# A change to a kernel

A Trainium2 kernel in Tile for eight cores. Each change is traced through the code before it is run; then its result is given, and at the end why.

## The inputs

From the reference program:

~~~python
D_MODEL = 2048
BATCH = 1
SEQ = 256
DEPTH = 2
N_EVEN = (DEPTH + 1) // 2
N_ODD = DEPTH // 2
EPS = 1e-6
D_FF = 4 * D_MODEL
GROUP_DIM = 128
D_A = D_MODEL // 2
D_B = D_MODEL - D_A
N_A_GROUPS = D_A // GROUP_DIM
CHUNK = 128
CONV_WIDTH = 31
D_AB_IN = 2 * D_A + 2 * D_B
N_HEADS = 16
Q_RANK = 512
KV_RANK = 512
NOPE_DIM = 128
ROPE_DIM = 64
V_DIM = 128
QK_DIM = NOPE_DIM + ROPE_DIM
D_MLA_IN = Q_RANK + KV_RANK + ROPE_DIM
ROPE_THETA = 10000.0
Q_BLOCK = 128
ATTN_SCALE = QK_DIM ** -0.5
kernel_name = "hybrid_sgu_conv_mla_adaln_trunk"
_drawn_inputs = setup_float32
def setup_float32(seed: int = 0) -> dict:
    key = jax.random.key(0)
    ks = jax.random.split(key, 32)
    f = jnp.float32
    nrm = lambda k, shp, sc: jax.random.normal(k, shp, f) * sc
    d = D_MODEL
    return {
        "x": nrm(ks[0], (BATCH, SEQ, d), 1.0),
        "c": nrm(ks[1], (BATCH, d), 1.0),
        "norm1_g": 1.0 + nrm(ks[2], (DEPTH, d), 0.02),
        "norm2_g": 1.0 + nrm(ks[3], (DEPTH, d), 0.02),
        "ada_w": nrm(ks[4], (DEPTH, d, 6 * d), 0.5 * d ** -0.5),
        "ada_b": nrm(ks[5], (DEPTH, 6 * d), 0.01),
        "mlp_w1": nrm(ks[6], (DEPTH, d, D_FF), d ** -0.5),
        "mlp_w2": nrm(ks[7], (DEPTH, D_FF, d), D_FF ** -0.5),
        "ab_w_in": nrm(ks[8], (N_EVEN, d, D_AB_IN), d ** -0.5),
        "sgu_norm_g": 1.0 + nrm(ks[9], (N_EVEN, N_A_GROUPS, GROUP_DIM), 0.02),
        "sgu_w": nrm(ks[10], (N_EVEN, N_A_GROUPS, CHUNK, CHUNK), CHUNK ** -0.5),
        "sgu_b": 1.0 + nrm(ks[11], (N_EVEN, N_A_GROUPS, CHUNK), 0.02),
        "conv_w": nrm(ks[12], (N_EVEN, CONV_WIDTH, D_B), CONV_WIDTH ** -0.5),
        "conv_b": nrm(ks[13], (N_EVEN, D_B), 0.01),
        "conv_ln_g": 1.0 + nrm(ks[14], (N_EVEN, D_B), 0.02),
        "conv_ln_b": nrm(ks[15], (N_EVEN, D_B), 0.01),
        "ab_w_out": nrm(ks[16], (N_EVEN, D_A + D_B, d), (D_A + D_B) ** -0.5),
        "mla_w_in": nrm(ks[17], (N_ODD, d, D_MLA_IN), d ** -0.5),
        "mla_q_norm_g": 1.0 + nrm(ks[18], (N_ODD, Q_RANK), 0.02),
        "mla_kv_norm_g": 1.0 + nrm(ks[19], (N_ODD, KV_RANK), 0.02),
        "mla_w_uq": nrm(ks[20], (N_ODD, Q_RANK, N_HEADS * QK_DIM), Q_RANK ** -0.5),
        "mla_w_ukv": nrm(ks[21], (N_ODD, KV_RANK, N_HEADS * (NOPE_DIM + V_DIM)), KV_RANK ** -0.5),
        "mla_q_head_g": 1.0 + nrm(ks[22], (N_ODD, QK_DIM), 0.02),
        "mla_k_head_g": 1.0 + nrm(ks[23], (N_ODD, QK_DIM), 0.02),
        "mla_w_out": nrm(ks[24], (N_ODD, N_HEADS * V_DIM, d), (N_HEADS * V_DIM) ** -0.5),
    }
def setup_float32(seed=0):
    import zlib
    import numpy as np
    out = dict(_drawn_inputs(seed))
    spreads = {}
    factors = {'norm1_g': 8.0,
     'norm2_g': 4.595,
     'sgu_norm_g': 24.179,
     'sgu_b': 8.0,
     'conv_b': 64.0,
     'conv_ln_g': 64.0,
     'conv_ln_b': 64.0,
     'mla_q_norm_g': 30.126,
     'mla_kv_norm_g': 34.966,
     'mla_q_head_g': 31.25,
     'mla_k_head_g': 27.158}
    for name, (base, spread) in spreads.items():
        noise = np.random.default_rng([zlib.crc32(name.encode()), seed]).standard_normal(out[name].shape)
        drawn = base * np.exp(spread * noise) if base else spread * noise
        out[name] = __import__('jax').numpy.asarray(drawn.astype(out[name].dtype))
    for name, factor in factors.items():
        out[name] = (out[name] * factor).astype(out[name].dtype)
    return out
def setup_inputs():
    return {k: jnp.asarray(v).astype(jnp.bfloat16) for k, v in setup_float32(0).items()}
~~~

## The kernel

This version passes the check below. Parts that the changes do not touch are left out, as marked.

~~~python
import numpy as np
import concourse.bass as bass
from concourse import mybir
T = ("core_a", "core_b", "hbm")
G = [list(range(8))]
F32 = mybir.dt.float32
F16 = mybir.dt.float16
BF = mybir.dt.bfloat16
FR = mybir.dt.float32r
AF = mybir.ActivationFunctionType
OP = mybir.AluOpType
AX = mybir.AxisListType
EPS = 1e-6
XS = 1.0 / 16.0
SCALE = 192 ** -0.5
ORDER = """
tab p p p a05 vec a11 g0 r0 r0 p p p p a10 sh1 p p g1 f0 f0 f0 f0 f0 w r1 r1 i0 f1 f1 i0 f1 f1 f1 w i0 i0 wr late w
b0 b0 b0 b0 i1 b0 w i1 b0 w i1 i1 a12 w b0 a14 w b0 b0 b0 b0 b0 b0 b1 b1 b1 b1 a13 sh2 w n0 n0 n0 b1 b1
d0 m0 m0 m0 m0 b1 b1 m0 m0 b1 b1 b1 b1 b1 m0 m0 n1 m0 n1 m0 n1 m0 m0 d1 m0
x0 q0 q0 q0 q0 m1 m1 m1 m1 m1 m1 m1 m1 m1 a15 x1 q0 q0 gb q0 q0 q0 q1 z0 q1 z0 q1 z0 q1 z0 q1 q1 z1 q1 q1 z1 q1 z1 z1
"""
CUTS = [13,13,44,46,48,49,82,92,93,95,99,103,145,145,145,145,145]
def input_shard_spec():
    return {
        "x": (None, None, T),
        "norm1_g": (None, T),
        "norm2_g": (None, T),
        "mlp_w1": (None, None, T),
        "mlp_w2": (None, T, None),
        "sgu_norm_g": (None, T, None),
        "sgu_w": (None, T, None, None),
        "sgu_b": (None, T, None),
        "conv_w": (None, None, T),
        "conv_b": (None, T),
        "conv_ln_g": (None, T),
        "conv_ln_b": (None, T),
        "mla_w_in": (None, T, None),
        "mla_w_uq": (None, None, T),
        "mla_w_ukv": (None, None, T),
        "mla_w_out": (None, T, None),
    }
def _rope_tables():
    inv = 10000.0 ** (-np.arange(0, 64, 2, dtype=np.float32) / np.float32(64))
    ang = np.arange(256, dtype=np.float32)[:, None] * inv.astype(np.float32)[None, :]
    co, si = np.cos(ang).astype(np.float32), np.sin(ang).astype(np.float32)
    return np.concatenate([co, co], 1), np.concatenate([-si, si], 1)
def kernel(tc, ins, outs):
    from contextlib import ExitStack
    with ExitStack() as es:
        _body(tc, ins, outs, es)
def _body(tc, ins, outs, es):
    nc = tc.nc
    ins = {k: v[tuple(slice(None) for _ in v.shape)] for k, v in ins.items()}
    out = outs[0]
    dve, act, pool, pe, sp = nc.vector, nc.scalar, nc.gpsimd, nc.tensor, nc.sync
    cpool = es.enter_context(tc.sbuf_pool(name="const", bufs=1))
    wp = es.enter_context(tc.sbuf_pool(name="wts", bufs=1))
    ap_ = es.enter_context(tc.sbuf_pool(name="acts", bufs=2))
    psp = es.enter_context(tc.psum_pool(name="psp", bufs=8))
    def acc(shape):
        return psp.tile(shape, F32, name="acc", tag="ps")
    def sm(shape, dt=F32):
        return psp.tile(shape, dt, name="sm", tag="ps")
    wdmas, plan, gates, cuts = [], [], [], list(CUTS)
    depth = {}
    def sync_on(d, other, why):
        tc.add_manual_dep(d.ins, other.ins.name,
                          mybir.DependencyInfo(mybir.DependencyClass.Sync, mybir.DependencyReason.DATA), reason=why)
    def wload(dst, src, q):
        d = sp.dma_start(out=dst, in_=src)
        if len(wdmas) >= q:
            sync_on(d, wdmas[-q], "bounded weight queue")
        while gates:
            sync_on(d, gates.pop(), "behind an exchange")
        wdmas.append(d)
    def emit(n):
        for _ in range(n):
            if plan:
                plan.pop(0)[1]()
    def need(key):
        while any(k == key for k, _ in plan):
            emit(1)
    def gate(ins_):
        gates.append(ins_)
        emit(cuts.pop(0) - len(wdmas))
    pid = sp.partition_id()
    pida = act.partition_id()
    cin = cpool.tile([128, 16], BF, name="cin")
    act.dma_start(out=cin[:], in_=ins["c"][0].rearrange("(p k) -> p k", k=16))
    xin = cpool.tile([128, 2, 256], BF, name="xin")
    act.dma_start(out=xin[:], in_=ins["x"][0].rearrange("(h t) f -> t h f", t=128))
    rowa = cpool.tile([32, 128], BF, name="rowa")
    act.dma_start(out=rowa[0:4, :], in_=ins["norm1_g"].rearrange("l (j p) -> (l j) p", p=128))
    act.dma_start(
        out=rowa[8:32, :],
        in_=ins["ada_b"].rearrange("l (c s) -> (l c) s", c=6)[:, bass.ds(pida * 256, 256)].rearrange(
            "a (j p) -> a j p", p=128))
    act.dma_start(out=rowa[4:8, :], in_=ins["norm2_g"].rearrange("l (j p) -> (l j) p", p=128))
    rowb = cpool.tile([35, 128], BF, name="rowb")
    rowc = cpool.tile([12, 128], BF, name="rowc")
    vc = cpool.tile([128, 13], F32, name="vc")
    sguw = cpool.tile([128, 128], BF, name="sguw")
    sgub = cpool.tile([128, 128], BF, name="sgub")
    co, si = _rope_tables()
    coT = nc.inline_tensor(np.ascontiguousarray(np.concatenate([co.T, co.T], 0)), name="rope_cos_t")
    siT = nc.inline_tensor(np.ascontiguousarray(np.concatenate([si.T, si.T], 0)), name="rope_sin_t")
    cos_t = cpool.tile([128, 256], F32, name="cos_t")
    sin_t = cpool.tile([128, 256], F32, name="sin_t")
    cos_f = cpool.tile([128, 2, 16], F32, name="cos_f")
    sin_f = cpool.tile([128, 2, 16], F32, name="sin_f")
    act.dma_start(out=cos_f[:], in_=coT[:, :].rearrange("p (h t) -> p h t", h=2)[:, :, bass.ds(pida * 16, 16)])
    act.dma_start(out=sin_f[:], in_=siT[:, :].rearrange("p (h t) -> p h t", h=2)[:, :, bass.ds(pida * 16, 16)])
    def small_loads_ab():
        pool.dma_start(out=rowb[0:31, :], in_=ins["conv_w"][0])
        pool.dma_start(out=rowb[31:32, :], in_=ins["sgu_norm_g"][0])
        pool.dma_start(out=rowb[32:33, :], in_=ins["conv_b"])
        pool.dma_start(out=rowb[33:34, :], in_=ins["conv_ln_g"])
        pool.dma_start(out=rowb[34:35, :], in_=ins["conv_ln_b"])
        pool.dma_start(out=sguw[:], in_=ins["sgu_w"][0, 0])
        pool.dma_start(out=sgub[:], in_=ins["sgu_b"][0].to_broadcast((128, 128)))
    def small_loads_mla():
        pool.dma_start(out=rowc[0:4, :], in_=ins["mla_q_norm_g"][0].rearrange("(m p) -> m p", p=128))
        pool.dma_start(out=rowc[4:8, :], in_=ins["mla_kv_norm_g"][0].rearrange("(m p) -> m p", p=128))
        pool.dma_start(out=rowc[8:9, 0:64], in_=ins["mla_k_head_g"][:, 128:192])
        pool.dma_start(out=rowc[8:9, 64:128], in_=ins["mla_k_head_g"][:, 128:192])
        pool.dma_start(out=rowc[9:10, :], in_=ins["mla_q_head_g"][:, 0:128])
        pool.dma_start(out=rowc[10:11, :], in_=ins["mla_k_head_g"][:, 0:128])
        pool.dma_start(out=rowc[11:12, 0:64], in_=ins["mla_q_head_g"][:, 128:192])
        pool.dma_start(out=rowc[11:12, 64:128], in_=ins["mla_q_head_g"][:, 128:192])
    tiles = {}
    def later(key, name, shape, tag, bufs, parts, q):
        n = parts(None)
        for i in range(n):
            def go(i=i):
                if i == 0:
                    tiles[key] = wp.tile(shape, BF, name=name, tag=tag, bufs=bufs)
                dst, src = parts(tiles[key], i)
                wload(dst, src, q)
            plan.append((key, go))
    def load_ada(l, c, q=3):
        src = ins["ada_w"][l].rearrange("(p k) f -> p k f", k=16)
        def parts(t, i=None):
            if t is None:
                return 4
            return t[:, 4 * i:4 * i + 4, :], src[:, 4 * i:4 * i + 4, bass.ds(pid * 256 + c * 2048, 256)]
        later(("ada", l, c), "ada", [128, 16, 256], "ada", 4, parts, q)
    diag2 = [wp.tile([128, 16, 128], BF, name="diag", tag="w2", bufs=8) for _ in range(2)]
    absrc = ins["ab_w_in"][0].rearrange("(k p) (c f) -> p k c f", p=128, c=4)
    def load_abin(c, k8):
        def parts(t, i=None):
            if t is None:
                return 4
            k, m = 4 * (i // 2), i % 2
            return (t[:, k:k + 4, m, :], absrc[:, 8 * k8 + k:8 * k8 + k + 4, 2 * c + m, bass.ds(pid * 128, 128)])
        later(("abin", c, k8), "abin", [128, 8, 2, 128], "abin", 4, parts, 4)
    def load_rows(key, name, tag, bufs, src, n, q=3):
        def parts(t, i=None):
            if t is None:
                return n
            w = 2048 // n
            return t[:, i * w:(i + 1) * w], src[:, i * w:(i + 1) * w]
        later(key, name, [128, 2048], tag, bufs, parts, q)
    def load_w1(l, ks=range(16)):
        src = ins["mlp_w1"][l].rearrange("(k p) f -> p k f", p=128)
        for k in ks:
            def parts(t, i=None, k=k):
                return 1 if t is None else (t[:], src[:, k, :])
            later(("w1", l, k), "w1", [128, 1024], "w1", 16, parts, 3)
    def load_w2(l, q):
        for k in range(8):
            load_rows(("w2", l, k), "w2", "w2", 8, ins["mlp_w2"][l][k * 128:(k + 1) * 128], 2, q)
    def load_one(key, name, shape, src):
        wsrc = list(src)
        def parts(t, i=None):
            return len(wsrc) if t is None else (wsrc[i][0](t), wsrc[i][1])
        later(key, name, shape, "abin", 4, parts, 3)
    def W(*key):
        need(key)
        return tiles[key]
    load_w1(0, [0])
    load_ada(0, 1, 4)
    load_ada(0, 0, 4)
    for c in (1, 0):
        for k8 in range(2):
            load_abin(c, k8)
    load_ada(0, 2, 4)
    for i in range(2):
        load_rows(("about", i), "about", "about", 2, ins["ab_w_out"][0][bass.ds(pid * 128 + i * 1024, 128), :], 2)
    load_ada(0, 4)
    load_ada(0, 3)
    load_w1(0, range(1, 16))
    load_w2(0, 4)
    load_ada(0, 5)
    load_ada(1, 1)
    load_ada(1, 0)
    wsrc = ins["mla_w_in"][0].rearrange("(j p) f -> p j f", p=128)
    for j in range(2):
# ... lines 198 to 203 left out
    for i in range(2):
        load_rows(("wmo", i), "wmo", "about", 2, ins["mla_w_out"][0][i * 128:(i + 1) * 128], 2)
    plan.append((("rope",), lambda: wload(cos_t[:], coT[:, :], 3)))
    plan.append((("rope",), lambda: wload(sin_t[:], siT[:, :], 3)))
    load_ada(1, 2)
    load_ada(1, 4)
    load_ada(1, 3)
    load_w1(1)
    load_w2(1, 3)
    load_ada(1, 5)
    emit(cuts.pop(0))
    wz = cpool.tile([128, 512], BF, name="wz")
    dve.memset(wz[:], 0.0)
    def warm(n):
        ps = acc([128, 512])
        for _ in range(n):
            pe.matmul(ps[:], lhsT=idb[:], rhs=wz[:], start=True, stop=True)
    id16 = cpool.tile([128, 128], F16, name="id16")
    idb = cpool.tile([128, 128], BF, name="idb")
    id32 = cpool.tile([128, 128], F32, name="id32")
    pool.memset(idb[:], 0.0)
    pool.affine_select(out=idb[:], in_=idb[:], compare_op=OP.not_equal, fill=1.0, base=0,
                       pattern=[[-1, 128]], channel_multiplier=1)
    pool.tensor_copy(out=id16[:], in_=idb[:])
    pool.tensor_copy(out=id32[:], in_=idb[:])
    ones32 = cpool.tile([128, 128], F32, name="ones32")
    dve.memset(ones32[:], 1.0)
    onesr = cpool.tile([128, 128], FR, name="onesr")
    dve.tensor_copy(out=onesr[:], in_=ones32[:])
    onesb = cpool.tile([128, 128], BF, name="onesb")
    dve.memset(onesb[:], 1.0)
    lnc = cpool.tile([128, 1], F32, name="lnc")
    dve.memset(lnc[:], 1.0 / 1024)
    o128 = cpool.tile([128, 128], BF, name="o128")
    dve.tensor_scalar(out=o128[:], in0=ones32[:], scalar1=1.0 / 128, scalar2=None, op0=OP.mult)
    o512 = cpool.tile([128, 128], BF, name="o512")
    dve.tensor_scalar(out=o512[:], in0=ones32[:], scalar1=1.0 / 512, scalar2=None, op0=OP.mult)
    ob64 = cpool.tile([128, 128], BF, name="ob64")
# ... lines 242 to 245 left out
    ln16 = cpool.tile([128, 1], F32, name="ln16")
    dve.memset(ln16[:], float(-np.log(XS)))
    mhalf = cpool.tile([128, 2], F32, name="mhalf")
    dve.memset(mhalf[:, 0:1], -0.5)
    dve.memset(mhalf[:, 1:2], EPS)
    epst = mhalf[:, 1:2]
    maskb = cpool.tile([128, 128], BF, name="maskb")
# ... lines 253 to 255 left out
    perm = cpool.tile([128, 128], FR, name="perm")
# ... lines 257 to 260 left out
    cth = cpool.tile([128, 16], F32, name="cth")
    act.activation(out=cth[:], in_=cin[:], func=AF.Tanh, scale=0.5)
    small_loads_ab()
    ch = cpool.tile([128, 16], F32, name="ch")
    dve.tensor_scalar(out=ch[:], in0=cin[:], scalar1=0.5, scalar2=None, op0=OP.mult)
    cact = cpool.tile([128, 16], F16, name="cact")
# ... lines 267 to 269 left out
    va = cpool.tile([128, 32], F32, name="va")
    dve.tensor_copy(out=va[:], in_=vps[:])
    xT = []
    for h in range(2):
# ... lines 274 to 276 left out
        t = cpool.tile([128, 2, 128], F32, name=f"xT{h}")
        dve.tensor_copy(out=t[:], in_=ps[:])
        xT.append(t)
    def diag(k):
        return diag2[k // 16][:, k % 16, :]
    wst = cpool.tile([128, 128], BF, name="wst")
    vb = cpool.tile([128, 35], F32, name="vb")
    lnh = cpool.tile([128, 2], F32, name="lnh")
    def ab_consts():
        vps2 = sm([128, 35], BF)
        pe.transpose(vps2[:], rowb[:], idb[0:35, 0:35])
        dve.tensor_copy(out=vb[:], in_=vps2[:])
        wps = sm([128, 128], BF)
        pe.transpose(wps[:], sguw[:], idb[:])
        return wps
    def ab_diag(wps):
        for k in range(31):
            if k % 2 == 0:
                act.activation(out=diag(k), in_=idb[:], func=AF.Copy, scale=vb[:, k:k + 1])
            else:
                dve.tensor_scalar(out=diag(k), in0=idb[:], scalar1=vb[:, k:k + 1], scalar2=None, op0=OP.mult)
        dve.tensor_copy(out=wst[:], in_=wps[:])
        pool.affine_select(out=wst[:], in_=wst[:], compare_op=OP.is_ge, fill=0.0, base=0,
                           pattern=[[1, 128]], channel_multiplier=-1)
        dve.tensor_scalar(out=lnh[:], in0=vb[:, 33:35], scalar1=0.5, scalar2=None, op0=OP.mult)
    ybuf = cpool.tile([128, 30 + 256], F16, name="ybuf")
    dve.memset(ybuf[:, 0:30], 0.0)
    mod = [cpool.tile([128, 12], F32, name=f"mod{l}") for l in range(2)]
    der = [cpool.tile([128, 12], F32, name=f"der{l}") for l in range(2)]
    shc = [cpool.tile([128, 4], F16, name=f"shc{l}") for l in range(2)]
    def ada(l, c):
        wt = W("ada", l, c)
        ps = sm([128, 2])
        for j in range(2):
            for k in range(16):
                pe.matmul(ps[:, j:j + 1], lhsT=wt[:, k, j * 128:(j + 1) * 128], rhs=cact[:, k:k + 1],
                          start=(k == 0), stop=(k == 15))
        o = 8 + l * 12 + c * 2
        m = mod[l][:, c * 2:c * 2 + 2]
        dve.tensor_tensor(out=m, in0=ps[:], in1=va[:, o:o + 2], op=OP.add)
        if c in (1, 4):
            g = (0 if c == 1 else 4) + l * 2
            d = der[l][:, c * 2:c * 2 + 2]
            dve.scalar_tensor_tensor(out=d, in0=m, scalar=1.0, in1=va[:, g:g + 2], op0=OP.add, op1=OP.mult)
            dve.tensor_scalar(out=d, in0=d, scalar1=XS, scalar2=None, op0=OP.mult)
        elif c in (0, 3):
            q = 0 if c == 0 else 2
            dve.tensor_copy(out=shc[l][:, q:q + 2], in_=m)
        elif c == 5:
            dve.tensor_scalar(out=der[l][:, 10:12], in0=m, scalar1=64.0, scalar2=None, op0=OP.mult)
    def gs(l, n):
        return der[l][:, 2:4] if n == 1 else der[l][:, 8:10]
    def shf(l, n):
        return shc[l][:, 0:2] if n == 1 else shc[l][:, 2:4]
    def allgather(h, dst, src, pat):
        with tc.collective(replica_groups=G, shared_outs=[dst], sems=1, stream=f"s{h}") as cc:
            inc = cc.remote_dma_broadcast_einops(dst.bitcast(mybir.dt.uint16), src.bitcast(mybir.dt.uint16), remote_sem=cc.sems[0], repeat=pat)
            cc.wait_inc(cc.sems[0], inc, acquire=[dst])
    def alltoall(h, dst, src, pat):
        with tc.collective(replica_groups=G, shared_outs=[dst], sems=1, stream=f"s{h}") as cc:
            inc = cc.remote_dma_broadcast_einops(dst.bitcast(mybir.dt.uint16), src.bitcast(mybir.dt.uint16), remote_sem=cc.sems[0], rearrange=pat)
            cc.wait_inc(cc.sems[0], inc, acquire=[dst])
    pay = []
    for h in range(2):
        t = cpool.tile([128, 262], F16, name=f"pay{h}")
        dve.memset(t[:], 0.0)
        pay.append(t)
    def squares(h):
        sq = ap_.tile([128, 2, 128], BF, name="sq", tag="t5", bufs=9)
        act.activation(out=sq[:], in_=xT[h][:], func=AF.Square)
        return sq
    def stats(h):
        sq = squares(h)
        ps = sm([128, 1])
        for j in range(2):
            pe.matmul(ps[:], lhsT=sq[:, j, :], rhs=onesb[:, 0:1], start=(j == 0), stop=(j == 1))
        act.copy(out=pay[h][:, 260:262].bitcast(F32), in_=ps[:])
    def payload_shift(l, n):
        dve.tensor_copy(out=pay[0][:, 0:260].rearrange("p (j c) -> p j c", c=130)[:, :, 128:129],
                        in_=shf(l, n).unsqueeze(2))
    last = [None]
    def payload(h, l, n):
        x = xT[h]
        p = pay[h]
        g = gs(l, n)
        for j in range(2):
            last[0] = dve.tensor_scalar(out=p[:, j * 130:j * 130 + 128], in0=x[:, j, :], scalar1=g[:, j:j + 1],
                                        scalar2=None, op0=OP.mult)
        return p
    def gather_h(h):
        gate(last[0])
        r = ap_.tile([128, 8, 262], F16, name="hg", tag="hg")
        allgather(h, r[:], pay[h][:], "R p f -> S p R f")
        return r
    def rstd_diag(r):
        st = ap_.tile([128, 4], F32, name="st", tag="st")
        dve.tensor_reduce(out=st[:, 0:1], in_=r[:, :, 260:262].bitcast(F32).rearrange("p r o -> p (r o)"),
                          axis=AX.X, op=OP.add)
        rs = rstd_col(st, 1.0 / 2048)
        dg = ap_.tile([128, 128], FR, name="dg", tag="t5", bufs=9)
        dve.tensor_scalar(out=dg[:], in0=id32[:], scalar1=rs, scalar2=1.0 / XS, op0=OP.mult, op1=OP.mult)
        return dg
    def rstd_bc(dg):
        ps = sm([128, 128])
        pe.matmul(ps[:], lhsT=onesr[:], rhs=dg[:], start=True, stop=True)
        rb = ap_.tile([128, 128], F32, name="rb", tag="rb")
        act.copy(out=rb[:], in_=ps[:])
        return rb
    def rstd_col(st, scale):
        dve.tensor_scalar(out=st[:, 1:2], in0=st[:, 0:1], scalar1=scale, scalar2=EPS, op0=OP.mult, op1=OP.add)
        pool.tensor_tensor(out=st[:, 2:3], in0=st[:, 1:2], in1=mhalf[:, 0:1], op=OP.pow)
        return st[:, 2:3]
    def bc(ap2, n, at=1):
        return ap2.unsqueeze(at).to_broadcast((ap2.shape[0], n, ap2.shape[1]) if at == 1 else (ap2.shape[0], ap2.shape[1], n))
    def kt(r, k):
        return r[:, k // 2, (k % 2) * 130:(k % 2) * 130 + 129]
    def out_proj(h, lhs, rhs, nk, kouter=False):
        y = ap_.tile([128, 16, 128], F16, name="yo", tag="yo")
        banks = {}
        order = [(b, k) for k in range(nk) for b in range(4)] if kouter else [(b, k) for b in range(4) for k in range(nk)]
        for b, k in order:
            if k == 0:
                banks[b] = acc([128, 4, 128])
            for d in range(4):
                dd = b * 4 + d
                pe.matmul(banks[b][:, d, :], lhsT=lhs(k)[:, dd * 128:(dd + 1) * 128], rhs=rhs(k),
                          start=(k == 0 and d == 0), stop=(k == nk - 1 and d == 3))
            if k < nk - 1:
                if (kouter and b == 3) or (not kouter and nk == 8 and k == 3):
                    yield
                continue
            yield
            if b == 3:
                act.copy(out=y[:, 12:14, :], in_=banks[b][:, 0:2])
                lt = dve.tensor_copy(out=y[:, 14:16, :], in_=banks[b][:, 2:4])
            elif b % 2 == 0:
                act.copy(out=y[:, b * 4:(b + 1) * 4, :], in_=banks[b][:])
            else:
                dve.tensor_copy(out=y[:, b * 4:(b + 1) * 4, :], in_=banks[b][:])
        gate(lt)
        r = ap_.tile([128, 8, 2, 128], F16, name="yr", tag="yr", bufs=3)
        alltoall(h, r[:], y[:], "R p (S j) t -> S p R j t")
        yr[h] = r
        yield
    yr = [None, None]
    def resid(h, r, gate):
        ps = resid_mm(r)
        resid_add(h, ps, gate)
    def resid_mm(r):
        ps = sm([128, 2, 128])
        for R in range(8):
            pe.matmul(ps[:], lhsT=id16[:], rhs=r[:, R], start=(R == 0), stop=(R == 7))
        return ps
    def resid_add(h, ps, gate):
        x = xT[h]
        for j in range(2):
            dve.scalar_tensor_tensor(out=x[:, j, :], in0=ps[:, j, :], scalar=gate[:, j:j + 1], in1=x[:, j, :],
                                     op0=OP.mult, op1=OP.add)
    xg = [None, None]
    def gained(h):
        t = ap_.tile([128, 2, 128], F32, name="xg", tag="t1k", bufs=6)
        for j in range(2):
            dve.tensor_scalar(out=t[:, j, :], in0=xT[h][:, j, :], scalar1=der[1][:, 2 + j:3 + j], scalar2=None,
                              op0=OP.mult)
        g = ap_.tile([128, 2], F32, name="gg", tag="gg")
        dve.tensor_tensor(out=g[:], in0=der[0][:, 10:12], in1=der[1][:, 2:4], op=OP.mult)
        xg[h] = (t, g)
    def resid0(h):
        ps = resid_mm(yr[h])
        yield
        t, g = xg[h]
        for j in range(2):
            dve.scalar_tensor_tensor(out=pay[h][:, j * 130:j * 130 + 128], in0=ps[:, j, :], scalar=g[:, j:j + 1],
                                     in1=t[:, j, :], op0=OP.mult, op1=OP.add)
        resid_add(h, ps, der[0][:, 10:12])
        yield
    ab = cpool.tile([128, 2, 2, 128], F16, name="ab")
    mh2 = cpool.tile([128, 2], F32, name="mh2")
    dve.memset(mh2[:], -0.5)
    lneps = cpool.tile([128, 4], F32, name="lneps")
    dve.memset(lneps[:, 0:2], 0.0)
    dve.memset(lneps[:, 2:4], EPS / 8)
    biasab = cpool.tile([128, 4], F32, name="biasab")
    hbias = cpool.tile([128, 1], F32, name="hbias")
    def ab_mm(r, h, c):
        bk = acc([128, 2, 129])
        n = 129 if h == 0 else 128
        for k in range(16):
            for m in range(2):
                pe.matmul(bk[:, m, 0:n], lhsT=W("abin", c, k // 8)[:, k % 8, m, :], rhs=kt(r, k)[:, 0:n],
                          start=(k == 0 and m == 0), stop=(k == 15 and m == 1))
        return bk
    def ab_evac(h, c, b, rb):
        if h == 0:
            act.copy(out=biasab[:, 2 * c:2 * c + 2], in_=b[:, :, 128])
            if c == 1:
                dve.tensor_scalar(out=hbias[:], in0=b[:, 1, 128:129], scalar1=0.5, scalar2=None, op0=OP.mult)
        t = ap_.tile([128, 2, 128], F32, name="abt", tag="t1k", bufs=6)
        dve.tensor_tensor(out=t[:], in0=b[:, :, 0:128], in1=bc(rb[:], 2), op=OP.mult)
        return t
    def ab_glu(h, t):
        sg = ap_.tile([128, 128], F32, name="sg", tag="t5", bufs=9)
        act.activation(out=sg[:], in_=t[:, 1, :], func=AF.Tanh, scale=0.5, bias=hbias[:])
        dve.tensor_scalar(out=sg[:], in0=sg[:], scalar1=0.5, scalar2=0.5, op0=OP.mult, op1=OP.add)
        dve.scalar_tensor_tensor(out=ybuf[:, 30 + h * 128:158 + h * 128], in0=t[:, 0, :], scalar=biasab[:, 2:3],
                                 in1=sg[:], op0=OP.add, op1=OP.mult)
    yc = cpool.tile([128, 2, 2, 128], F32, name="yc")
    def ab_conv(h):
        cps = sm([128, 128])
        for k in range(31):
            pe.matmul(cps[:], lhsT=diag(k), rhs=ybuf[:, h * 128 + k:h * 128 + k + 128], start=(k == 0), stop=(k == 30))
        act.activation(out=yc[:, 0, h], in_=cps[:], func=AF.Identity, bias=vb[:, 32:33])
        act.activation(out=yc[:, 1, h], in_=cps[:], func=AF.Square, bias=vb[:, 32:33])
    def ab_stats():
        sps = sm([128, 4])
        for h in range(2):
            for i in range(2):
                pe.matmul(sps[:, 2 * i + h:2 * i + h + 1], lhsT=yc[:, i, h, :], rhs=lnc[:, 0:1], start=True, stop=True)
        sp_ = ap_.tile([128, 8], F16, name="lnp", tag="lnp")
        dve.tensor_tensor(out=sp_[:].bitcast(F32), in0=sps[:], in1=lneps[:], op=OP.add)
        lr = ap_.tile([128, 8, 8], F16, name="lnr", tag="lnr")
        allgather(0, lr[:], sp_[:], "R p f -> S p R f")
        return lr
    def ab_sgu(h, t):
        uv = ap_.tile([128, 2, 128], F16, name="uv", tag="t5", bufs=9)
        act.activation(out=uv[:, 1, :], in_=t[:, 1, :], func=AF.Gelu_apprx_tanh, bias=biasab[:, 1:2])
        yield
        vp = sm([128, 128], F16)
        pe.transpose(vp[:], uv[:, 1, :], id16[:])
        st = ap_.tile([128, 4], F32, name="st", tag="st")
        vsq = ap_.tile([128, 128], F32, name="vsq", tag="t5", bufs=9)
        act.activation(out=vsq[:], in_=vp[:], func=AF.Square, accum_out=st[:, 0:1])
        act.activation(out=uv[:, 0, :], in_=t[:, 0, :], func=AF.Gelu_apprx_tanh, bias=biasab[:, 0:1])
        rv = rstd_col(st, 1.0 / 128)
        yield
        vn = ap_.tile([128, 128], F16, name="vn", tag="t5", bufs=9)
        dve.tensor_scalar(out=vn[:], in0=vp[:], scalar1=rv, scalar2=None, op0=OP.mult)
        mp = sm([128, 128])
        pe.matmul(mp[:], lhsT=vn[:], rhs=wst[:], start=True, stop=True)
        yield
        mx = ap_.tile([128, 128], F32, name="mx", tag="t5", bufs=9)
        dve.scalar_tensor_tensor(out=mx[:], in0=mp[:], scalar=vb[:, 31:32], in1=sgub[:], op0=OP.mult, op1=OP.add)
        dve.tensor_tensor(out=ab[:, 0, h, :], in0=mx[:], in1=uv[:, 0, :], op=OP.mult)
        yield
    def ab_ln1(lr):
        s4 = ap_.tile([128, 4], F32, name="s4", tag="s4")
        dve.tensor_reduce(out=s4[:], in_=lr[:].bitcast(F32).rearrange("p r s -> p s r"), axis=AX.X, op=OP.add)
        v = ap_.tile([128, 4], F32, name="v4", tag="v4")
        for h in range(2):
            dve.scalar_tensor_tensor(out=v[:, h:h + 1], in0=s4[:, h:h + 1], scalar=s4[:, h:h + 1], in1=s4[:, 2 + h:3 + h],
                                     op0=OP.mult, op1=OP.subtract)
        dve.tensor_scalar(out=v[:, 0:2], in0=v[:, 0:2], scalar1=-1.0, scalar2=EPS, op0=OP.mult, op1=OP.max)
        pool.tensor_tensor(out=v[:, 2:4], in0=v[:, 0:2], in1=mh2[:], op=OP.pow)
        return s4, v
    def ab_ln2(h, s4, v):
        dg = ap_.tile([128, 2, 128], FR, name="dg2", tag="t1k", bufs=6)
        dve.tensor_scalar(out=dg[:, 0, :], in0=id32[:], scalar1=v[:, 2 + h:3 + h], scalar2=None, op0=OP.mult)
        dve.tensor_scalar(out=dg[:, 1, :], in0=id32[:], scalar1=v[:, 2 + h:3 + h], scalar2=s4[:, h:h + 1],
                          op0=OP.mult, op1=OP.mult)
        ps = sm([128, 2, 128])
        pe.matmul(ps[:], lhsT=onesr[:], rhs=dg[:], start=True, stop=True)
        return ps
    def ab_ln3(h, ps):
        z = ap_.tile([128, 128], F32, name="z", tag="t5", bufs=9)
        dve.scalar_tensor_tensor(out=z[:], in0=yc[:, 0, h, :], scalar=lnh[:, 0:1], in1=ps[:, 0, :],
                                 op0=OP.mult, op1=OP.mult)
        z2 = ap_.tile([128, 128], F32, name="z2", tag="t5", bufs=9)
        dve.scalar_tensor_tensor(out=z2[:], in0=ps[:, 1, :], scalar=lnh[:, 0:1], in1=z[:],
                                 op0=OP.mult, op1=OP.subtract)
        th = ap_.tile([128, 128], F32, name="th", tag="t5", bufs=9)
        lt = act.activation(out=th[:], in_=z2[:], func=AF.Tanh, scale=-1.0, bias=lnh[:, 1:2])
        z3 = ap_.tile([128, 128], F32, name="z3", tag="t5", bufs=9)
        dve.tensor_scalar(out=z3[:], in0=z2[:], scalar1=-1.0, scalar2=lnh[:, 1:2], op0=OP.mult, op1=OP.add)
        return lt, th, z3
    def ab_ln4(h, th, z3):
        dve.scalar_tensor_tensor(out=ab[:, 1, h, :], in0=th[:], scalar=1.0, in1=z3[:], op0=OP.add, op1=OP.mult)
    bias1 = [cpool.tile([128, 8], F32, name=f"bias1_{l}") for l in range(2)]
    aa = [None, None]
    GR = {0: [(0, 3), (3, 6), (6, 8)], 1: [(0, 4), (4, 8)]}
    def mlp1_mm(h, l, r, ps, m0, m1, k):
        n = 129 if h == 0 else 128
        for m in range(m0, m1):
            pe.matmul(ps[:, m - m0, :], lhsT=W("w1", l, k)[:, m * 128:(m + 1) * 128], rhs=kt(r, k)[:, 0:n],
                      start=(k == 0 and m == m0), stop=(k == 15 and m == m1 - 1))
    def mlp1_evac(h, l, a, rb, ps, m0, m1):
        if h == 0:
            dve.tensor_scalar(out=bias1[l][:, m0:m1], in0=ps[:, :, 128], scalar1=0.125, scalar2=None, op0=OP.mult)
        t = ap_.tile([128, m1 - m0, 128], F32, name="mt", tag="t2k", bufs=2)
        dve.tensor_tensor(out=t[:], in0=ps[:, :, 0:128], in1=bc(rb[:], m1 - m0), op=OP.mult)
        u = ap_.tile([128, m1 - m0, 128], F16, name="mu_", tag="t1k", bufs=6)
        for m in range(m0, m1):
            act.activation(out=u[:, m - m0, :], in_=t[:, m - m0, :], func=AF.Relu, scale=0.125,
                           bias=bias1[l][:, m:m + 1])
        dve.tensor_tensor(out=a[:, m0:m1, :], in0=u[:], in1=u[:], op=OP.mult)
    def mlp1(h, l, dg):
        a = ap_.tile([128, 8, 128], F16, name="a", tag="a")
# ... lines 573 to 575 left out
        for g, (m0, m1) in enumerate(GR[h]):
# ... lines 577 to 586 left out
    def mlp1_both(l, dg, lead=4):
        banks = []
        for h in range(2):
            aa[h] = ap_.tile([128, 8, 128], F16, name="a", tag="a")
# ... lines 591 to 606 left out
        for g, (m0, m1) in enumerate(GR[1]):
            mlp1_evac(1, l, aa[1], rb[1], banks[1][g], m0, m1)
    xtok, gateb = [], []
    def final_prep(h):
        ps = sm([128, 256])
        for j in range(2):
            pe.transpose(ps[:, j * 128:(j + 1) * 128], xT[h][:, j, :], id32[:])
        t = ap_.tile([128, 256], F32, name="xtok", tag="t1k", bufs=6)
        act.copy(out=t[:], in_=ps[:])
        return t
    def gate_prep():
        dg = ap_.tile([128, 2, 128], FR, name="dg2", tag="t1k", bufs=6)
        for j in range(2):
            dve.tensor_scalar(out=dg[:, j, :], in0=id32[:], scalar1=der[1][:, 10 + j:11 + j], scalar2=None, op0=OP.mult)
        ps = sm([128, 256])
        pe.matmul(ps[:], lhsT=onesr[:], rhs=dg[:].rearrange("p j t -> p (j t)"), start=True, stop=True)
        t = ap_.tile([128, 256], F32, name="gateb", tag="t1k", bufs=6)
        act.copy(out=t[:], in_=ps[:])
        gateb.append(t)
    fin = [[None, None], [None, None]]
    def mlp2_tok(h):
        a = aa[h]
        y = ap_.tile([128, 2, 8, 128], F16, name="yo", tag="yo")
        wv = [W("w2", 1, k)[:].rearrange("p (s j c) -> p s j c", s=8, j=2) for k in range(8)]
        for j in range(2):
# ... lines 632 to 639 left out
            r = ap_.tile([128, 8, 128], F16, name="yrj", tag="yr", bufs=3)
# ... lines 641 to 643 left out
    def final(h):
        og = ap_.tile([128, 8, 2, 128], BF, name="og", tag="hg")
        for j in range(2):
# ... lines 647 to 651 left out
            t = ap_.tile([128, 128], F32, name="ft", tag="t5", bufs=9)
            dve.tensor_tensor(out=t[:], in0=ps[:], in1=gateb[0][:, j * 128:(j + 1) * 128], op=OP.mult)
            o = ap_.tile([128, 128], BF, name="ot", tag="ot")
# ... lines 655 to 660 left out
    def mlp2(h, l, kouter=False):
        a = aa[h]
        return out_proj(h, lambda k: W("w2", l, k), lambda k: a[:, k, :], 8, kouter)
    W9 = 9 * 16
    PW = W9 + 32 + 10
    kT = cpool.tile([128, 2, 256], F16, name="kT")
    krz = cpool.tile([128, 2, 256], F16, name="krz")
    pool.memset(krz[:], 0.0)
    vt = cpool.tile([128, 2, 2, 128], F16, name="vt")
    mbias = cpool.tile([128, 10], F32, name="mbias")
    ln1 = []
    pls, crs = [None, None], [None, None]
    wqr = cpool.tile([128, 4, 128], BF, name="wqr")
    def mla_front(h):
# ... lines 675 to 677 left out
        pl = ap_.tile([128, 8, PW], F16, name="pl", tag="pl", bufs=1)
        pool.memset(pl[:, :, PW - 1:PW] if h == 0 else pl[:, :, W9 + 32:PW], 0.0)
        def evac(eng, bk, b, q0, q1):
            o = pl[:, :, b * 48 + q0 * 16:b * 48 + q1 * 16].rearrange("p s (m t) -> p s m t", t=16)
            return eng(out=o, in_=bk[:, q0:q1, 0:128].rearrange("p m (s t) -> p s m t", t=16))
# ... lines 683 to 704 left out
        r = ap_.tile([128, 8, PW], F16, name="plr", tag="yr", bufs=3)
# ... lines 706 to 709 left out
    def mla_mid(h):
        r = pls[h]
        ps = sm([128, PW])
        for R in range(8):
# ... lines 714 to 718 left out
        ms = ap_.tile([128, 16], F32, name="ms", tag="ms")
        dve.tensor_reduce(out=ms[:], in_=r[:, :, W9:W9 + 32].bitcast(F32).rearrange("p r t -> p t r"),
                          axis=AX.X, op=OP.add)
        ln1.append(act.activation(out=ms[:], in_=ms[:], func=AF.Ln, scale=1.0 / 2048, bias=epst))
# ... lines 723 to 726 left out
        c = ap_.tile([128, 9, 16], F32, name="c9", tag="c9")
        dve.tensor_tensor(out=c[:], in0=ps[:, 0:W9].rearrange("p (m t) -> p m t", t=16), in1=bc(ms[:], 9), op=OP.mult)
        dve.tensor_tensor(out=c[:], in0=c[:], in1=bc(mbias[:, 0:9], 16, at=2), op=OP.add)
        c2 = ap_.tile([128, 9, 16], BF, name="c92", tag="c92")
        act.activation(out=c2[:], in_=c[:], func=AF.Square)
        cg = ap_.tile([128, 9, 16], F32, name="cg", tag="cg")
# ... lines 733 to 741 left out
        r2 = ap_.tile([128, 3, 16], F32, name="r2", tag="r2")
        act.activation(out=r2[:], in_=p2[:], func=AF.Ln, bias=epst)
        act.activation(out=r2[:], in_=r2[:], func=AF.Exp, scale=-0.5)
        cn = ap_.tile([128, 9, 16], F16, name="cn", tag="cn")
        kr = ap_.tile([128, 16], FR, name="kr", tag="kr")
# ... lines 747 to 752 left out
        kr1 = ap_.tile([128, 16], F32, name="kr1", tag="kr1")
        dve.tensor_tensor(out=kr1[:], in0=kr[:].bitcast(F32), in1=cos_f[:, h, :], op=OP.mult)
        kr2 = ap_.tile([128, 16], F32, name="kr2", tag="kr2")
        dve.tensor_tensor(out=kr2[:], in0=p3[:], in1=sin_f[:, h, :], op=OP.mult)
        gate(dve.tensor_tensor(out=cn[:, 8, :], in0=kr1[:], in1=kr2[:], op=OP.add))
        cr = ap_.tile([128, 8, 9, 16], F16, name="cr", tag="cr")
# ... lines 759 to 761 left out
    def mla_back(h):
# ... lines 763 to 774 left out
        sk = ap_.tile([128, 2, 128], BF, name="sk", tag="t1k", bufs=6)
# ... lines 776 to 782 left out
        sq = ap_.tile([128, 3, 128], BF, name="sq3", tag="t15", bufs=2)
        act.activation(out=sq[:], in_=pq[:], func=AF.Square)
        q0 = ap_.tile([128, 128], FR, name="q0", tag="t5", bufs=9)
# ... lines 786 to 789 left out
        cT = ap_.tile([128, 4, 128], F16, name="cT", tag="cT")
# ... lines 791 to 793 left out
        rk = ap_.tile([128, 2, 128], F32, name="rk", tag="t1k", bufs=6)
        act.activation(out=rk[:], in_=nk_[:], func=AF.Ln, bias=epst)
        act.activation(out=rk[:], in_=rk[:], func=AF.Exp, scale=-0.5)
        nq_ = acc([128, 3, 128])
        pe.matmul(nq_[:, 0:2, :], lhsT=o128[:], rhs=sq[:, 0:2, :], start=True, stop=True)
        pe.matmul(nq_[:, 2, :], lhsT=ob64[:], rhs=sq[:, 2, :], start=True, stop=True)
# ... lines 800 to 805 left out
        rq = ap_.tile([128, 3, 128], F32, name="rq", tag="t15", bufs=2)
        act.activation(out=rq[:], in_=nq_[:], func=AF.Ln, bias=epst)
        act.activation(out=rq[:], in_=rq[:], func=AF.Exp, scale=-0.5)
        q1 = ap_.tile([128, 128], F32, name="q1", tag="t5", bufs=9)
        dve.tensor_tensor(out=q1[:], in0=q0[:].bitcast(F32), in1=cos_t[:, hs], op=OP.mult)
        q2 = ap_.tile([128, 128], F32, name="q2", tag="t5", bufs=9)
        dve.tensor_tensor(out=q2[:], in0=pr_[:], in1=sin_t[:, hs], op=OP.mult)
        dve.tensor_tensor(out=q1[:], in0=q1[:], in1=q2[:], op=OP.add)
        dve.tensor_tensor(out=kT[:, :, hs], in0=pk[:], in1=rk[:], op=OP.mult)
        act.copy(out=vt[:, h, :, :], in_=pv[:])
        qT = ap_.tile([128, 3, 128], F16, name="qT", tag="t1k", bufs=6)
        dve.scalar_tensor_tensor(out=qT[:, 0:2, :], in0=pq[:, 0:2, :], scalar=vc[:, 12:13], in1=rq[:, 0:2, :],
# ... lines 818 to 820 left out
        mxx = ap_.tile([128, 2], F32, name="mxx", tag="mxx")
        sums = ap_.tile([128, 2], F32, name="sme", tag="sme")
        pr = ap_.tile([128, 2, 256], F16, name="pr", tag="t1k", bufs=6)
        pT = ap_.tile([128, 2, 2, 128], F16, name="pT", tag="t1k", bufs=6)
        oT = ap_.tile([128, 2, 128], F16, name="oT", tag="t5", bufs=9)
        for e in range(2):
            sc = acc([128, nk])
            pe.matmul(sc[:], lhsT=qT[:, e, :], rhs=kT[:, e, 0:nk], start=True, stop=False)
            pe.matmul(sc[:], lhsT=qT[:, 2, :], rhs=krz[:, e, 0:nk], start=False, stop=False)
# ... lines 830 to 836 left out
        for e in range(2):
            dve.reciprocal(out=sums[:, e:e + 1], in_=sums[:, e:e + 1])
            dr = ap_.tile([128, 128], F16, name="dr", tag="t5", bufs=9)
            dve.tensor_scalar(out=dr[:], in0=id16[:], scalar1=sums[:, e:e + 1], scalar2=None, op0=OP.mult)
            tp = sm([128, nb, 128])
            for b in range(nb):
                pe.matmul(tp[:, b, :], lhsT=pr[:, e, b * 128:(b + 1) * 128], rhs=dr[:], start=True, stop=True)
            (act.copy if e == 0 else dve.tensor_copy)(out=pT[:, e, 0:nb, :], in_=tp[:])
        yield
        for e in range(2):
            op_ = sm([128, 128])
            for b in range(nb):
                pe.matmul(op_[:], lhsT=vt[:, b, e, :], rhs=pT[:, e, b, :], start=(b == 0), stop=(b == nb - 1))
            (act.copy if e == 0 else dve.tensor_copy)(out=oT[:, e, :], in_=op_[:])
        yield
        for _ in out_proj(h, lambda k: W("wmo", k), lambda k: oT[:, k, :], 2):
            yield
    H = range(2)
    rr = [None, None]
    def next_h(h, l, n):
        stats(h)
        payload(h, l, n)
        rr[h] = gather_h(h)
    def step(g, n=1):
        for _ in range(n):
            next(g)
    def drain(g):
        for _ in g:
            pass
    E = mybir.EngineType
    es.enter_context(tc.manual_schedule(engines={E.PE, E.Activation, E.DVE, E.SP}))
    for h in H:
        stats(h)
    wps = ab_consts()
    ada(0, 1)
    for h in H:
        payload(h, 0, 1)
    ada(0, 0)
    payload_shift(0, 1)
    for h in H:
        rr[h] = gather_h(h)
    ab_diag(wps)
    dg = rstd_diag(rr[0])
    bk0 = ab_mm(rr[0], 0, 1)
    rb0 = rstd_bc(dg)
    dg = rstd_diag(rr[1])
    ab_glu(0, ab_evac(0, 1, bk0, rb0))
    bk1 = ab_mm(rr[1], 1, 1)
    rb1 = rstd_bc(dg)
    ab_glu(1, ab_evac(1, 1, bk1, rb1))
    ab_conv(0)
    ab_conv(1)
    bk0 = ab_mm(rr[0], 0, 0)
    lr = ab_stats()
    t0 = ab_evac(0, 0, bk0, rb0)
    g0 = ab_sgu(0, t0)
    step(g0)
    bk1 = ab_mm(rr[1], 1, 0)
    step(g0)
    g1 = ab_sgu(1, ab_evac(1, 0, bk1, rb1))
    s4, v4 = ab_ln1(lr)
    step(g1)
    step(g0)
    step(g1)
    ada(0, 2)
    lp0 = ab_ln2(0, s4, v4)
    step(g0)
    step(g1)
    lp1 = ab_ln2(1, s4, v4)
    lt0, th0, z0 = ab_ln3(0, lp0)
    step(g1)
    o0 = out_proj(0, lambda k: W("about", k), lambda k: ab[:, k, 0, :], 2, kouter=True)
    step(o0)
    ab_ln4(0, th0, z0)
    lt1, th1, z1 = ab_ln3(1, lp1)
    step(o0)
    ab_ln4(1, th1, z1)
    drain(o0)
    drain(out_proj(1, lambda k: W("about", k), lambda k: ab[:, k, 1, :], 2))
    for c in (4, 3):
        ada(0, c)
    payload_shift(0, 2)
    for h in H:
        resid(h, yr[h], mod[0][:, 4:6])
        next_h(h, 0, 2)
    small_loads_mla()
    dgs = [rstd_diag(rr[h]) for h in H]
    mlp1_both(0, dgs)
    drain(mlp2(0, 0, kouter=True))
    def vecs():
        vps3 = sm([128, 12], BF)
        pe.transpose(vps3[:], rowc[:], idb[0:12, 0:12])
        dve.tensor_copy(out=vc[:, 0:12], in_=vps3[:])
        dve.tensor_tensor(out=vc[:, 12:13], in0=vc[:, 9:10], in1=vc[:, 10:11], op=OP.mult)
    def wrope():
        dve.tensor_copy(out=wqr[:].rearrange("p m (e f) -> p m e f", f=64),
                        in_=W("wuq")[:].rearrange("p m (e f) -> p m e f", f=192)[:, :, :, 128:192])
    late_ok = [False]
    def late_loads():
        late_ok[0] = True
    def after_mla(h):
        ps = resid_mm(yr[h])
        yield
        resid_add(h, ps, mod[1][:, 4:6])
        yield
        next_h(h, 1, 2)
        yield
    pre = []
    def table():
        pre.append(act.preload_act_table_set("natural_log_exp_and_others"))
    def dg_of(h):
        dgs[h] = rstd_diag(rr[h])
    gens = {"r0": resid0(0), "r1": resid0(1), "n0": after_mla(0), "n1": after_mla(1), "p": mlp2(1, 0), "i0": mla_mid(0), "i1": mla_mid(1), "f0": mla_front(0), "f1": mla_front(1),
            "b0": mla_back(0), "b1": mla_back(1), "m0": mlp1(0, 1, dgs), "m1": mlp1(1, 1, dgs),
            "q0": mlp2_tok(0), "q1": mlp2_tok(1), "z0": final(0), "z1": final(1)}
    acts_ = {"vec": vecs, "wr": wrope, "tab": table, "late": late_loads, "w": lambda: warm(2),
             "a05": lambda: ada(0, 5), "a11": lambda: ada(1, 1), "a10": lambda: ada(1, 0), "a12": lambda: ada(1, 2),
             "a14": lambda: ada(1, 4), "a13": lambda: ada(1, 3), "a15": lambda: ada(1, 5),
             "sh1": lambda: payload_shift(1, 1), "sh2": lambda: payload_shift(1, 2),
             "g0": lambda: gained(0), "g1": lambda: gained(1),
             "d0": lambda: dg_of(0), "d1": lambda: dg_of(1),
             "x0": lambda: xtok.append(final_prep(0)), "x1": lambda: xtok.append(final_prep(1)), "gb": gate_prep}
    for tok in ORDER.split():
        if tok in gens:
            next(gens[tok])
        else:
            acts_[tok]()
    for g in gens.values():
        assert next(g, g) is g, "a stage is not finished"
~~~

## The check

Each version is built for the chip and then run in the instruction-level simulator with its race detector on. The run must end, and the outputs must be finite and agree with the reference within bounds. A version can fail by a data race, a semaphore race, a deadlock, NaN or inf, wrong values, a read of memory that it has not written, or a refusal by the build. The simulator fills memory that was never written with NaN and refuses most reads of bytes that still belong to an earlier tile. Tile gives a tile its slot at its first write; tiles of one tag take their slots in the order in which the code first writes them, while other ready work may be reordered; a deadlock over slots is found when the kernel is built.

## Change 1, to the kernel above

~~~diff
--- before.py
+++ after.py
@@ -19,7 +19,7 @@
 d0 m0 m0 m0 m0 b1 b1 m0 m0 b1 b1 b1 b1 b1 m0 m0 n1 m0 n1 m0 n1 m0 m0 d1 m0
 x0 q0 q0 q0 q0 m1 m1 m1 m1 m1 m1 m1 m1 m1 a15 x1 q0 q0 gb q0 q0 q0 q1 z0 q1 z0 q1 z0 q1 z0 q1 q1 z1 q1 q1 z1 q1 z1 z1
 """
-CUTS = [13,13,44,46,48,49,82,92,93,95,99,103,145,145,145,145,145]
+CUTS = [11,11,13,15,36,38,40,42,79,84,88,93,97,103,137,137,137,137,137]
 def input_shard_spec():
     return {
         "x": (None, None, T),
@@ -27,6 +27,7 @@
         "norm2_g": (None, T),
         "mlp_w1": (None, None, T),
         "mlp_w2": (None, T, None),
+        "ab_w_in": (None, None, T),
         "sgu_norm_g": (None, T, None),
         "sgu_w": (None, T, None, None),
         "sgu_b": (None, T, None),
@@ -108,6 +109,12 @@
     sin_t = cpool.tile([128, 256], F32, name="sin_t")
     cos_f = cpool.tile([128, 2, 16], F32, name="cos_f")
     sin_f = cpool.tile([128, 2, 16], F32, name="sin_f")
+    ownc = np.zeros((128, 8, 2), np.float32)
+    ownc[:, :4, 0] = 1.0
+    ownc[:, 4:, 1] = 1.0
+    ownT = nc.inline_tensor(ownc.reshape(128, 16), name="own_half")
+    own = cpool.tile([128, 2], F32, name="own")
+    act.dma_start(out=own[:], in_=ownT[:, bass.ds(pida * 2, 2)])
     act.dma_start(out=cos_f[:], in_=coT[:, :].rearrange("p (h t) -> p h t", h=2)[:, :, bass.ds(pida * 16, 16)])
     act.dma_start(out=sin_f[:], in_=siT[:, :].rearrange("p (h t) -> p h t", h=2)[:, :, bass.ds(pida * 16, 16)])
     def small_loads_ab():
@@ -145,14 +152,13 @@
             return t[:, 4 * i:4 * i + 4, :], src[:, 4 * i:4 * i + 4, bass.ds(pid * 256 + c * 2048, 256)]
         later(("ada", l, c), "ada", [128, 16, 256], "ada", 4, parts, q)
     diag2 = [wp.tile([128, 16, 128], BF, name="diag", tag="w2", bufs=8) for _ in range(2)]
-    absrc = ins["ab_w_in"][0].rearrange("(k p) (c f) -> p k c f", p=128, c=4)
-    def load_abin(c, k8):
+    absrc = ins["ab_w_in"][0].rearrange("(k p) f -> p k f", p=128)
+    def load_abin(q):
         def parts(t, i=None):
             if t is None:
-                return 4
-            k, m = 4 * (i // 2), i % 2
-            return (t[:, k:k + 4, m, :], absrc[:, 8 * k8 + k:8 * k8 + k + 4, 2 * c + m, bass.ds(pid * 128, 128)])
-        later(("abin", c, k8), "abin", [128, 8, 2, 128], "abin", 4, parts, 4)
+                return 2
+            return t[:, 2 * i:2 * i + 2, :], absrc[:, 4 * q + 2 * i:4 * q + 2 * i + 2, :]
+        later(("abin", q), "abin", [128, 4, 512], "abin", 4, parts, 4)
     def load_rows(key, name, tag, bufs, src, n, q=3):
         def parts(t, i=None):
             if t is None:
@@ -178,11 +184,10 @@
         need(key)
         return tiles[key]
     load_w1(0, [0])
+    load_ada(0, 0, 4)
     load_ada(0, 1, 4)
-    load_ada(0, 0, 4)
-    for c in (1, 0):
-        for k8 in range(2):
-            load_abin(c, k8)
+    for q in range(4):
+        load_abin(q)
     load_ada(0, 2, 4)
     for i in range(2):
         load_rows(("about", i), "about", "about", 2, ins["ab_w_out"][0][bass.ds(pid * 128 + i * 1024, 128), :], 2)
@@ -299,6 +304,9 @@
         pool.affine_select(out=wst[:], in_=wst[:], compare_op=OP.is_ge, fill=0.0, base=0,
                            pattern=[[1, 128]], channel_multiplier=-1)
         dve.tensor_scalar(out=lnh[:], in0=vb[:, 33:35], scalar1=0.5, scalar2=None, op0=OP.mult)
+    owni = cpool.tile([128, 2, 128], F16, name="owni")
+    for q in range(2):
+        dve.tensor_scalar(out=owni[:, q, :], in0=id16[:], scalar1=own[:, q:q + 1], scalar2=None, op0=OP.mult)
     ybuf = cpool.tile([128, 30 + 256], F16, name="ybuf")
     dve.memset(ybuf[:, 0:30], 0.0)
     mod = [cpool.tile([128, 12], F32, name=f"mod{l}") for l in range(2)]
@@ -458,13 +466,36 @@
     dve.memset(lneps[:, 2:4], EPS / 8)
     biasab = cpool.tile([128, 4], F32, name="biasab")
     hbias = cpool.tile([128, 1], F32, name="hbias")
-    def ab_mm(r, h, c):
-        bk = acc([128, 2, 129])
-        n = 129 if h == 0 else 128
+    def ab_mm(r, h):
+        n = 129 - h
+        groups = [(0, 2), (2, 4)] if h == 0 else [(0, 4)]
+        banks = [acc([128, m1 - m0, n]) for m0, m1 in groups]
         for k in range(16):
-            for m in range(2):
-                pe.matmul(bk[:, m, 0:n], lhsT=W("abin", c, k // 8)[:, k % 8, m, :], rhs=kt(r, k)[:, 0:n],
-                          start=(k == 0 and m == 0), stop=(k == 15 and m == 1))
+            for bk, (m0, m1) in zip(banks, groups):
+                for m in range(m0, m1):
+                    pe.matmul(bk[:, m - m0, :], lhsT=W("abin", k // 4)[:, k % 4, m * 128:(m + 1) * 128],
+                              rhs=kt(r, k)[:, 0:n], start=(k == 0 and m == m0), stop=(k == 15 and m == m1 - 1))
+        return banks
+    def ab_share(h, banks):
+        n = 129 - h
+        y = ap_.tile([128, 8, n], F16, name="aby", tag="yo")
+        yv = y[:].rearrange("p (d m) f -> p d m f", d=2)
+        b0, b1 = (banks[0][:], banks[1][:]) if h == 0 else (banks[0][:, 0:2], banks[0][:, 2:4])
+        def dup(b):
+            return b.unsqueeze(1).to_broadcast((128, 2, 2, n))
+        act.copy(out=yv[:, :, 0:2, 0:n], in_=dup(b0))
+        lt = dve.tensor_copy(out=yv[:, :, 2:4, 0:n], in_=dup(b1))
+        gate(lt)
+        r = ap_.tile([128, 8, n], F16, name="abr", tag="yr", bufs=3)
+        alltoall(h, r[:], y[:].rearrange("p s f -> p (s f)"), "R p (S f) -> S p R f")
+        return r
+    def ab_own(h, c, r):
+        n = 129 - h
+        bk = acc([128, 2, n])
+        for m in range(2):
+            for q in range(2):
+                pe.matmul(bk[:, m, :], lhsT=owni[:, q, :], rhs=r[:, 2 * (2 * c + m) + q, 0:n],
+                          start=(m == 0 and q == 0), stop=(m == 1 and q == 1))
         return bk
     def ab_evac(h, c, b, rb):
         if h == 0:
@@ -485,8 +516,11 @@
         cps = sm([128, 128])
         for k in range(31):
             pe.matmul(cps[:], lhsT=diag(k), rhs=ybuf[:, h * 128 + k:h * 128 + k + 128], start=(k == 0), stop=(k == 30))
+            if k == 10:
+                yield
         act.activation(out=yc[:, 0, h], in_=cps[:], func=AF.Identity, bias=vb[:, 32:33])
         act.activation(out=yc[:, 1, h], in_=cps[:], func=AF.Square, bias=vb[:, 32:33])
+        yield
     def ab_stats():
         sps = sm([128, 4])
         for h in range(2):
@@ -868,43 +902,48 @@
     for h in H:
         stats(h)
     wps = ab_consts()
+    ada(0, 0)
+    payload_shift(0, 1)
     ada(0, 1)
     for h in H:
         payload(h, 0, 1)
-    ada(0, 0)
-    payload_shift(0, 1)
-    for h in H:
         rr[h] = gather_h(h)
+    warm(8)
     ab_diag(wps)
-    dg = rstd_diag(rr[0])
-    bk0 = ab_mm(rr[0], 0, 1)
-    rb0 = rstd_bc(dg)
-    dg = rstd_diag(rr[1])
-    ab_glu(0, ab_evac(0, 1, bk0, rb0))
-    bk1 = ab_mm(rr[1], 1, 1)
-    rb1 = rstd_bc(dg)
-    ab_glu(1, ab_evac(1, 1, bk1, rb1))
-    ab_conv(0)
-    ab_conv(1)
-    bk0 = ab_mm(rr[0], 0, 0)
+    dgs = [rstd_diag(rr[0])]
+    bk0 = ab_mm(rr[0], 0)
+    rb0 = rstd_bc(dgs[0])
+    r0 = ab_share(0, bk0)
+    dgs.append(rstd_diag(rr[1]))
+    bk1 = ab_mm(rr[1], 1)
+    rb1 = rstd_bc(dgs[1])
+    r1 = ab_share(1, bk1)
+    p1, p0 = ab_own(0, 1, r0), ab_own(0, 0, r0)
+    ab_glu(0, ab_evac(0, 1, p1, rb0))
+    c0 = ab_conv(0)
+    step(c0)
+    g0 = ab_sgu(0, ab_evac(0, 0, p0, rb0))
+    step(g0)
+    p1, p0 = ab_own(1, 1, r1), ab_own(1, 0, r1)
+    ab_glu(1, ab_evac(1, 1, p1, rb1))
+    step(c0)
+    step(g0)
+    c1 = ab_conv(1)
+    step(c1)
+    g1 = ab_sgu(1, ab_evac(1, 0, p0, rb1))
+    step(c1)
     lr = ab_stats()
-    t0 = ab_evac(0, 0, bk0, rb0)
-    g0 = ab_sgu(0, t0)
-    step(g0)
-    bk1 = ab_mm(rr[1], 1, 0)
-    step(g0)
-    g1 = ab_sgu(1, ab_evac(1, 0, bk1, rb1))
-    s4, v4 = ab_ln1(lr)
     step(g1)
     step(g0)
     step(g1)
-    ada(0, 2)
-    lp0 = ab_ln2(0, s4, v4)
     step(g0)
     step(g1)
+    step(g1)
+    ada(0, 2)
+    s4, v4 = ab_ln1(lr)
+    lp0 = ab_ln2(0, s4, v4)
     lp1 = ab_ln2(1, s4, v4)
     lt0, th0, z0 = ab_ln3(0, lp0)
-    step(g1)
     o0 = out_proj(0, lambda k: W("about", k), lambda k: ab[:, k, 0, :], 2, kouter=True)
     step(o0)
     ab_ln4(0, th0, z0)
~~~

### Trace

1. Hunks in diff order.
- `CUTS`: 17 entries become 19.
- Shard spec: `ab_w_in` is split eight ways on its last axis, giving 512 columns per core.
- `own`: new const [128,2] F32, loaded on the ACT queue from `ownT`.
- `load_abin`: four [128,4,512] tiles, two parts each, tag "abin".
- Load order: `ada(0,0)` comes before `ada(0,1)`.
- `owni`: new F16 [128,2,128].
- `ab_mm`: four column groups, two PSUM tiles for h=0 and one for h=1. `ab_share` (tags "yo", "yr", one gate, an all-to-all) and `ab_own` (one PSUM tile) are new.
- `ab_conv` becomes a generator.
- Main sequence: reordered, with `warm(8)` added.

2. Does the column ownership hold? 4096/8 = 512, so core s holds columns 512s to 512s+511. These are section s//2, half s%2, four blocks of 128. Destination D wants block D of every section, that is, column group D%4 from the core with s%2 = D//4.
- `yv = ...(d m) f`, d=2, puts group m in slots m and 4+m, so destination D gets group D%4 from every source.
- D=0 takes sources 0,2,4,6. D=5 takes group 1 of sources 1,3,5,7, and 512+128 = 640 = 5*128. D=7 takes group 3 of the odd sources, 512+384 = 896.
- `ab_own` reads `r[:, 2 * (2 * c + m) + q, 0:n]`, source = 2*section + half, and the old section index was also 2c+m.
- `ownc[:, :4, 0]` and `ownc[:, 4:, 1]` make q=0 live for pid<4 and q=1 otherwise.
The mapping closes at every destination. The unused half is multiplied by zero, and it is finite projection data.

3. Do rows of the weight match the activations? `absrc` k = 4q+2i, i=0,1. k=0 uses tile 0 row 0, k=9 uses tile 2 row 1, k=15 uses tile 3 row 3. `ab_mm` uses `k // 4`, `k % 4`, the same rows. The columns are `m*128`. Closed.

4. PSUM sizes and flags.
- h=0: two tiles of 2*129*4 = 1032 bytes. h=1: 4*128*4 = 2048 bytes, exactly one bank.
- Each group sets `start` only at k=0 and its first m. The later m find their bits clear and overwrite, then add, which the Trainium skill's PSUM page gives as the idiom for groups on disjoint columns of one bank.
- `ab_own`: start at (0,0). (0,1) adds, (1,0) overwrites on clear bits, (1,1) adds. The output fits at 1032 bytes.
- The conv group is suspended after k=10. Its cps tile is its own bank, so the `ab_own` starts in between clear other banks only.

5. Is there a bank conflict in `ab_share` at h=1, where ACT reads `banks[0][:, 0:2]` and DVE reads `[:, 2:4]` of one bank? That would be a collision if nothing ordered them. Tile serializes any same-bank pair of two engines, and these are one tile. `ab_evac` at h=0 (ACT column 128, DVE columns 0:128) falls under the same ordering.

6. Operand legality.
- `dup(b)` is partition plus three free dims, one with step 0, as a source. The destination `yv[:, :, 0:2, 0:n]` has the matching shape (2,2,n) and names each element once.
- SBUF F16 at 258-byte rows is element aligned.
- The `owni` scalar is an SBUF [128,1] F32 and `id16` is written before it.
- `ab_own` multiplies F16 by F16 into F32.
- The all-to-all source is flattened to [128, 8n]: "R p (S f) -> S p R f" with S=8 gives f=n, and the destination is [128,8,n].
- `own` is filled by a DMA sliced like `cos_f`.
Nothing here is refused by a stated rule.

7. Are all bytes written before they are read? `y` has 8 slots: groups 0:2 from ACT and 2:4 from DVE, both d values, all n columns. `r` receives all eight sources, with `acquire=[dst]`. The `pay[0]` shift columns are now written by `payload_shift(0, 1)` before `payload(0,...)` and before `gather_h(0)`; the square sums come from `stats` earlier. `pay[1]` starts from a memset. Complete.

8. Is `hbias` or `biasab` read too early? `ab_glu(0, ab_evac(0, 1, p1, rb0))` writes columns 2:4 and hbias first. `ab_sgu(0, ab_evac(0, 0, p0, rb0))` writes columns 0:2 before the generator's first step. For h=1 they are only read. The rebound `p1, p0` are consumed under the right h.

9. The conv ranges. h=0 reads ybuf up to column 30+128-1 = 157, and `ab_glu(1)` writes from 158, so finishing c0 after it is safe. c1 starts after both halves are written. Both generators get two steps, so `yc` is whole before `ab_stats`. g0 steps: two before stats, then two; g1: four after. Each reaches its fourth yield, so `ab[:, 0, h]` is written before `out_proj` on that operand.

10. Weight plan and gates. The last cut falls from 145 to 137, eight fewer, matching the parts of abin 16→8. Cumulative: w1 1, ada00 5, ada01 9, abin 17, ada02 21, about 25, ada04 29, ada03 33, w1 48, w2 64, ada05 68, ada11 72, ada10 76.
- Initial 11: both needed ada tiles are in. Gate g0 emits 0, g1 emits 2 (13). `ab_mm` for h=0 then needs abin 2 and 3, giving 17.
- First share: 15-17 = -2, an empty range. Second share: 19 loads, to 36.
- Gates are DVE instructions issued earlier. The loads held by `lt` come after all abin loads that bk0 and bk1 need, so no cycle arises.
- There are two new `gate` calls and two new cuts, so the pops still match.

11. Could the later, larger cuts deadlock over slots? SP issues loads in plan order whatever the cuts. ada03 takes a slot freed by `ada(0,0)`, already computed. w2 needs diag slots, free after the convs, and w2 begins at load 49, emitted at n1 (79). The mla tiles take abin slots freed after bk1. Lines 198 to 203 are left out and are not judged.

12. Activation and PSUM slots.
- "yo" (2): aby0, aby1, then out_proj's y after the first send. "yr" (3): abr0, abr1, yr0, then yr1 in abr0's slot, whose readers are done. Both new tiles (2064 bytes) are below the tags' 4096.
- "t1k" (6): four abt, two dg2. "t5" (9): long-lived uv0 and uv1, with the rest short. "st" (2): g0's is read before a third is needed.
- PSUM (8): around the convs, cps0, p1, p0, vp0 and a few more, below eight, and every one is drained by code earlier than the next demand.
SBUF growth is about 520 bytes; the total cannot be formed.

13. Numerics. Exchanged values are un-normalised projections, x·g·XS of order 0.5 or 1 times a unit-gain weight, rounded once to F16, inside its range. rstd is still applied afterwards by `rb[h]`, per token and equal on all cores, and the bias column travels unscaled as before.

14. Streams: s0 carries gather, all-to-all, then the LN gather; s1 carries gather then all-to-all. Each uses its own `tc.collective` with its own sem, and code order is acyclic across identical cores. The Trainium skill does not say more about these collectives.

15. Weighing: no fault was found. The riskiest new access is `r[:, 2 * (2 * c + m) + q, 0:n]`, closed by the `ownc` halves and the duplicated slots in `yv`. Residual risk lies in the odd 258-byte exchange rows and in left-out lines. The forecast is a pass.

Verdict before the run: it passes the check (chance of passing: 83 in 100).

### Result

The version passed the check.

## Why change 1 passed

A near version read memory that it had not written, or went out of bounds:

~~~text
concourse.bass_interp.WorkerFailure: Worker process crashed during simulation: 1 (exit code 1), 2 (exit code 1)
Worker 1 raised RuntimeError: Attempt to read data for sbuf tensor aby_488 (id: 82) accessed memory that's partially uninitialized
(The other workers' errors are in this exception's `raised`, and on stderr.)
~~~

From that version to this one:

~~~diff
--- before.py
+++ after.py
@@ -479,5 +479,5 @@
     def ab_share(h, banks):
         n = 129 - h
-        y = ap_.tile([128, 8, 130], F16, name="aby", tag="yo")
+        y = ap_.tile([128, 8, n], F16, name="aby", tag="yo")
         yv = y[:].rearrange("p (d m) f -> p d m f", d=2)
         b0, b1 = (banks[0][:], banks[1][:]) if h == 0 else (banks[0][:, 0:2], banks[0][:, 2:4])
@@ -487,5 +487,5 @@
         lt = dve.tensor_copy(out=yv[:, :, 2:4, 0:n], in_=dup(b1))
         gate(lt)
-        r = ap_.tile([128, 8, 130], F16, name="abr", tag="yr", bufs=3)
+        r = ap_.tile([128, 8, n], F16, name="abr", tag="yr", bufs=3)
         alltoall(h, r[:], y[:].rearrange("p s f -> p (s f)"), "R p (S f) -> S p R f")
         return r
~~~

The place most likely to break is the send in `ab_share`: `y[:].rearrange("p s f -> p (s f)")` reads every byte of `y`, so every byte must have been written. The two writers fill `yv[:, :, 0:2, 0:n]` and `yv[:, :, 2:4, 0:n]`: both `d` values, all four column groups, columns 0 to n-1. With `y = ap_.tile([128, 8, n], ...)` that is the whole tile: 8*129 = 1032 elements per partition for half 0, 8*128 = 1024 for half 1.

The near version made the tile 130 wide and kept the same writers. Column 129 of each slot stayed unwritten for half 0 (8 of 1040 elements), columns 128 and 129 for half 1 (16 of 1040). Its message names tile `aby_488` as "partially uninitialized". It does not name the reading instruction, but `y` is local to `ab_share`, which is printed whole, and the whole-tile send is its only reader. `abr` had to shrink as well, so that the pattern's `f` agrees on both sides. The deciding rule is the checker's, from the message and the check's description: a send like this one may not read bytes never written.

The mapping holds too: slots m and 4+m carry group m, and `ownc` selects even sources for cores 0 to 3 and odd ones for 4 to 7.

The trace in hindsight. Step 7 decided it: 8 slots, groups 0:2 from ACT and 2:4 from DVE, all n columns, in a tile exactly n wide. That is the line whose 130-wide form failed. Recounted and agreeing: eight fewer parts (145 and 137 are the last cuts; the left-out lines hide part of the plan), 17 to 19 cuts, 1032 and 2048 PSUM bytes, 2064 SBUF bytes, about 520 bytes of growth, four `abt` plus two `dg2` in six slots. Step 15's doubt about 258-byte rows is settled for the simulator; on a chip it is not run. Step 11 set aside the left-out lines, and its remark on the mla tiles rests partly on them. Step 14 went little beyond the stream order.

To carry over. When a change sends a whole staging tile to other cores, compare the tile's declared width with the columns its writers fill, for each half separately.
